# A change to a kernel

A Trainium2 kernel in raw Bass. Each change is traced through the code before it is run; then its result is given, and at the end why.

## The inputs

From the reference program:

~~~python
D_MODEL = 1024
BATCH = 1
SEQ = 256
DEPTH = 2
CHUNK = 64
N_META = 16
Q_BLOCK = 128
PAD = Q_BLOCK - N_META
N_A_LAYERS = DEPTH // 2
N_B_LAYERS = DEPTH - N_A_LAYERS
RMS_EPS = 1e-6
GN_EPS = 1e-5
ROPE_THETA = 10000.0
MASK_VALUE = -1e30
RET_HEADS = 4
RET_QK_DIM = D_MODEL // RET_HEADS
RET_V_DIM = 2 * D_MODEL // RET_HEADS
RET_IN = 2 * RET_HEADS * RET_QK_DIM + 2 * RET_HEADS * RET_V_DIM
MLA_HEADS = 8
MLA_NOPE = 128
MLA_ROPE = 64
MLA_V = 128
MLA_Q_RANK = 768
MLA_KV_RANK = 512
FFN_HIDDEN = ((8 * D_MODEL + 3 * 256 - 1) // (3 * 256)) * 256
DEPTH_2 = 1
H_A = 8
HD_A = 64
W_A = H_A * HD_A
MOBA_BLOCK = 256
MOBA_TOPK = 3
Q_CHUNK = 64
NUM_BUCKETS = 32
MAX_EXACT = NUM_BUCKETS // 2
MAX_DISTANCE = 128
H_B = 4
HD_B = 128
W_B = H_B * HD_B
CONV_K = 4
DN_CHUNK = 64
N_GROUPS = 4
EXPERTS_PER_GROUP = 8
TOPK_IN_GROUP = 2
D_FF_EXPERT = 256
D_IN = 3 * W_A + 4 * W_B + 2 * H_B + 2 * D_MODEL
N_MOD = 6
EPS = 1e-6
NEG = -1e30
_drawn_inputs = setup_inputs
def setup_inputs(seed=0):
    out = dict(first_inputs(seed))
    for name, value in second_inputs(seed + 1).items():
        if name != "x":
            out[name + "_2"] = value
    return out
def setup_inputs(seed=0):
    import zlib
    import numpy as np
    out = dict(_drawn_inputs(seed))
    spreads = {}
    factors = {'norm_mix_g': 3.749,
     'norm_ffn_g': 4.391,
     'ret_gn_g': 8.0,
     'mla_norm_kv_g': 8.0,
     'mla_kv_a_norm_g': 8.0,
     'mla_q_a_norm_g': 8.0,
     'rel_bias_2': 3.152,
     'final_norm_w_2': 7.78,
     'norm1_w_2': 8.0,
     'norm2_w_2': 4.781,
     'b_mod_2': 3.458,
     'onorm_w_2': 8.0,
     'b_rg_2': 8.0,
     'b_re_2': 23.304}
    for name, (base, spread) in spreads.items():
        noise = np.random.default_rng([zlib.crc32(name.encode()), seed]).standard_normal(out[name].shape)
        drawn = base * np.exp(spread * noise) if base else spread * noise
        out[name] = jnp.asarray(drawn.astype(out[name].dtype))
    for name, factor in factors.items():
        out[name] = (out[name] * factor).astype(out[name].dtype)
    return out
~~~

## The kernel

This version passes the check below. Parts that the changes do not touch are left out, as marked.

~~~python
import numpy as np
import concourse.bass as bass
from concourse import mybir
from concourse.alu_op_type import AluOpType as ALU
from contextlib import ExitStack
F32 = mybir.dt.float32
F32R = mybir.dt.float32r
I32 = mybir.dt.int32
ACT = mybir.ActivationFunctionType
AX = mybir.AxisListType
D = 1024
KD = 8
NMETA = 16
NX = 256
# ... lines 15 to 81 left out
    at, out = 0, {}
# ... lines 83 to 101 left out
NDEC = 656
# ... lines 103 to 106 left out
class Queue:
    def __init__(self, sem):
        self.sem, self.count, self.items, self.seen, self.clock = sem, 0, [], {}, 0.0
# ... lines 110 to 117 left out
    def wait_one(self, sem, n):
        self.clock = max(self.clock, WHEN.get((sem.name, n), 0.0) + 0.08)
        if self.seen.get(sem.name, 0) < n:
            self.seen[sem.name] = n
            self.items.append(lambda e: e.wait_ge(sem, n))
    def do(self, make, *after, cost=0.15):
        self.wait(*after)
        self.count += 1
        self.clock += cost
        WHEN[self.sem.name, self.count] = self.clock + 0.06
        self.items.append(lambda e: make(e).then_inc(self.sem, 1))
        return self.sem, self.count
# ... lines 130 to 147 left out
class Ring:
    busy = [0.0]
    def __init__(self, queue, sems):
        self.queue, self.sems, self.n = queue, sems, [0] * len(sems)
    def load(self, slot, out, in_, *after):
        self.n[slot] += 16
        sem, n = self.sems[slot], self.n[slot]
        self.queue.silent(lambda e: e.dma_start(out, in_).then_inc(sem, 16), *after)
        self.busy[0] = max(self.busy[0], self.queue.clock + 1.0) + width(out) * out.shape[0] * 4 / 360e3
        WHEN[sem.name, n] = self.busy[0] + 1.5
        return sem, n
# ... lines 159 to 162 left out
class Program:
    def __init__(self, nc, ctx, io):
        self.nc, self.ctx, self.io = nc, ctx, io
        self.sem = lambda name: ctx.enter_context(nc.semaphore(name))
        self.pe, self.act, self.dve, self.pool, self.sp = (Queue(self.sem(f"s_{n}")) for n in
                                                          ("pe", "act", "dve", "pool", "sp"))
        self.bank = [ctx.enter_context(nc.psum_tensor(f"bank{i}", [128, 512], F32)) for i in range(8)]
# ... lines 170 to 174 left out
        self.scratch_free = None
    def place(self, name, free, at, dtype=F32):
        size = 4
        for n in free:
            size *= n
        assert at % 32 == 0 and at >= SB0 and at + size <= SB1, (name, at, size)
        t = self.nc.alloc_sbuf_tensor_at(name, [128] + list(free), dtype, offset=at)
        return t, (at + size + 31) // 32 * 32
# ... lines 183 to 187 left out
    def now(self):
        return [(q.sem, q.count) for q in (self.pe, self.act, self.dve, self.pool)]
# ... lines 190 to 197 left out
    def tr(self, out, in_, ident, *after, last=False):
        f = lambda e: e.transpose(out, in_, ident)
        return self.pe.do(f, *after, cost=0.11) if last else self.pe.silent(f, *after, cost=0.11)
    def a(self, out, in_, func, *after, scale=1.0, bias=None, accum=None):
        kw = {"scale": scale}
        if bias is not None:
            kw["bias"] = bias
        if accum is not None:
            kw["accum_out"] = accum
        self.table(func)
        return self.act.do(lambda e: e.activation(out, in_, func, **kw), *after,
                           cost=0.1 + width(out) * 0.00083 + 0.09 * (bias is not None) + 0.09 * (not isinstance(scale, float)))
# ... lines 210 to 217 left out
    def stt(self, q, out, x, s, y, op0, op1, *after):
        return q.do(lambda e: e.scalar_tensor_tensor(out=out, in0=x, scalar=s, in1=y, op0=op0, op1=op1), *after,
                    cost=0.065 + min(width(out), 64) * 0.001 + width(out) * 0.00104)
# ... lines 221 to 229 left out
    def spawn(self, lane, *gens):
        for g in gens:
            self.lanes.setdefault(lane, []).append([g, None])
# ... lines 233 to 242 left out
    def step(self, lane):
        gens = self.lanes[lane]
        got = next(gens[0][0], "end")
# ... lines 246 to 259 left out
        for _ in range(STEPS[self.phase]):
# ... lines 261 to 276 left out
    def stream_init(self, at, nchunk):
# ... lines 278 to 288 left out
        self.raw_ring = Ring(self.sp, [self.sem(f"s_raw{i}") for i in range(NRAW + 2)])
# ... lines 290 to 338 left out
    def wide(self, banks, x, done):
        for k in range(len(x)):
# ... lines 341 to 345 left out
            for i, b in enumerate(banks):
# ... lines 347 to 351 left out
                got = self.mm(self.bank[b][:, :], hi[:, s], wl, False, end, last=True)
# ... lines 353 to 356 left out
    def group(self, bank, n, x, done):
        for k in range(len(x)):
            hi, lo, tok = self.wanted(x, k)
            end = k == len(x) - 1
            got = self.tile(bank, n, hi, lo, k == 0, end, self.bank_free[bank] if k == 0 else None, tok, last=end)
# ... lines 362 to 369 left out
    def groups(self, banks, n, x, done, at=None):
        toks = []
        for k in range(len(x)):
# ... lines 373 to 376 left out
            for b in banks:
                got = self.tile(b, n, hi, lo, k == 0, end, self.bank_free[b] if k == 0 else None, tok, last=end)
# ... lines 379 to 462 left out
def layer0(p):
    io, dve, pool, bank, free = p.io, p.dve, p.pool, p.bank, p.bank_free
    at = p.scratch
# ... lines 466 to 472 left out
    vraw, at = p.place("vraw", [4, NT], at)
    vtok, at = p.place("vtok", [3, 512], at)
    PT, at = p.place("PT", [NDEC], at)
    sg, at = p.place("sg", [4, NT], at)
    gm, at = p.place("gm", [2, NT], at)
    on, at = p.place("on", [3, 512], at)
    zt, at = p.place("zt", [2, NT], at)
    zh, at = p.place("zh", [16, NT], at, F32R)
    zl, at = p.place("zl", [16, NT], at, F32R)
# ... lines 482 to 491 left out
    st, at = p.place("bnst", [3, 6], at)
    mv, at = p.place("bnmv", [3, 2], at)
    rs, at = p.place("bnrs", [4, 3], at)
    sq, at = p.place("sq0", [NT], (at + 31) // 32 * 32)
    assert at <= SB1
    p.h_wait = None
    s_dec = Ring(p.sp, [p.sem("s_dec0"), p.sem("s_dec1")])
    s_cos = Ring(p.sp, [p.sem("s_cos")])
# ... lines 500 to 525 left out
        p.acc_free = done
# ... lines 527 to 535 left out
    zs = [None] * 16
# ... lines 537 to 552 left out
    def attention(hd, box):
# ... lines 554 to 568 left out
        pt = []
# ... lines 570 to 616 left out
        for i, (a, b) in enumerate(TILES):
            u = p.a(on[0:b - a, i, :], bank[ob[i]][0:b - a, :], ACT.Identity, t, z_done,
                    scale=rs[0:b - a, 1, i:i + 1], bias=rs[0:b - a, 3, i:i + 1])
# ... lines 620 to 690 left out
    dve, pool, bank, free = p.dve, p.pool, p.bank, p.bank_free
    layer = p.layer
    th, at = p.place(f"th{layer}", [KH, n], at, F32R)
    tl, at = p.place(f"tl{layer}", [KH, n], at, F32R)
    m1, at = p.place(f"m1_{layer}", [2, n], at)
    m3, at = p.place(f"m3_{layer}", [2, n], at)
    s1, at = p.place(f"s1_{layer}", [2, n], at)
    tp, at = p.place(f"tp{layer}", [2, n], at)
# ... lines 699 to 730 left out
        p.acc_free = [p.acc_free]
# ... lines 732 to 741 left out
def layer1(p, xq, xkv, norm):
    io, dve, pool, bank, free = p.io, p.dve, p.pool, p.bank, p.bank_free
    at = p.scratch
    ckvh, at = p.place("ckvh", [4, NT], at, F32R)
    ckvl, at = p.place("ckvl", [4, NT], at, F32R)
    cqh, at = p.place("cqh", [6, NX], at, F32R)
    cql, at = p.place("cql", [6, NX], at, F32R)
    ct, at = p.place("ct", [2, NT], at)
    kn, at = p.place("kn", [8, NT], at)
    kr, at = p.place("kr", [NT], at)
    xr, at = p.place("xr", [NT], at)
    yr, at = p.place("yr", [2, NT], at)
    vr = ct
    vt, at = p.place("vt", [3, 1024], at)
    qn, at = p.place("qn", [8, NX], at)
    qr, at = p.place("qr", [4, NX], at)
    R2, at = p.place("R2", [NT], at)
    sm, at = p.place("sm", [2, 416], at)
    ex, at = p.place("ex", [2, 416], at)
    mx, at = p.place("mx", [2, 8], at)
    pt1, at = p.place("pt1", [2, 384], at)
    pt0, _ = p.place("pt0", [2, NX], p.acc2_at)
# ... lines 764 to 767 left out
    tab, at = p.place("tab", [NTAB], at)
# ... lines 769 to 771 left out
    tab_in = Ring(p.sp, [p.sem("s_tab")]).load(0, tab[:, :], io["cst"][:, COFF["perm"]:COFF["perm"] + NTAB],
# ... lines 773 to 834 left out
    def values():
        for half in range(2):
            for hh in range(4):
# ... lines 838 to 846 left out
                if hh == 3:
                    p.need(lambda: ("R2", "col") in box, "norm")
                    for i, (a, b) in enumerate(TILES):
                        u = p.a(vt[0:b - a, i, 512 * half:512 * half + 512], bank[4 + i][0:b - a, :], ACT.Copy,
                                box[f"vt{i}"], box["R2", "col"][1],
                                scale=box["R2", "col"][0][0:b - a, i:i + 1])
# ... lines 853 to 870 left out
    def attend(h):
# ... lines 872 to 880 left out
        tm = []
# ... lines 882 to 888 left out
        for i, (o, n) in enumerate(((0, 144), (144, 272))):
            te.append(p.a(ex[:, i2, o:o + n], sm[:, i2, o:o + n], ACT.Exp, t, ptf[i2], scale=SC,
                          bias=mx[:, i2, 2 + i:3 + i], accum=mx[:, i2, 4 + i:5 + i]))
# ... lines 892 to 918 left out
    for pr in range(4):
# ... lines 920 to 944 left out
class Modulation:
    def __init__(self, p, at):
        self.p, self.step, self.limit = p, 0, MOD0
        self.bufs = []
# ... lines 949 to 951 left out
        self.out, at = p.place("msb", [512], at)
        self.ring = Ring(p.sp, [p.sem(f"s_wm{i}") for i in range(4)])
        self.inn, self.free, self.summed = {}, {}, None
        self.turned, self.hurry = 0, False
    def load(self, i):
        if i < self.limit and i not in self.inn:
            r, k = divmod(i, 8)
            c = r % 2 * (CW // 2)
            self.inn[i] = self.ring.load(i % 4, self.bufs[i % 4][:, :], self.p.io["wm"][r // 2 * 8 + k][:, c:c + CW // 2],
                                         self.free.get(i - 4), self.p.scratch_free)
# ... lines 962 to 967 left out
    def slabs(self):
        p = self.p
        bank = p.bank[7]
        while self.step < self.limit:
# ... lines 972 to 988 left out
            if k == 7:
# ... lines 990 to 995 left out
                if r % 2:
                    t = p.a(self.out[:, :], bank[:, :], ACT.Copy, t)
# ... lines 998 to 1012 left out
def bias_table(p, at):
    rb, at = p.place("rb", [8 + 768], at)
    row, at = p.place("brow", [384], at)
    s = Ring(p.sp, [p.sem("s_rb"), p.sem("s_rb2"), p.sem("s_skew")])
    t1 = s.load(0, rb[0:32, 0:8], p.io["relb"])
    t2 = s.load(1, rb[0:32, 8:776], p.io["onehot"])
    yield [t1, t2]
    t = p.mm(p.bank[7][0:8, 0:384], rb[0:32, 0:8], rb[0:32, 8:392], True, True, t1, t2, p.bank_free[7], last=True)
    t = p.stt(p.dve, row[0:8, :], p.bank[7][0:8, 0:384], 8.0, rb[0:8, 392:776], ALU.mult, ALU.add, t)
    p.bank_free[7] = [t]
    skew = p.io["skew"]
    src = row[0:8, :].unsqueeze(1).to_broadcast([8, 128, 384])
    p.skewed = s.load(2, bass.AP(tensor=skew.tensor, offset=0, ap=[[128 * 385, 8], [385, 128], [1, 384]]), src, t)
    p.outs.append(p.skewed)
def final_residual(p, ts):
# ... lines 1028 to 1031 left out
    def evac(m, b, tok):
# ... lines 1033 to 1035 left out
        na.add(hm, t, p.acc_free)
        read = na.read
        def then(u):
            xs[m] = (hi[:, m, :], lo[:, m, :], u)
            t = p.ts(p.dve, hm, hm, p.g("final_g")[:, m:m + 1], None, ALU.mult, None, u, read)
            nb.add(hm, t, p.acc_free)
# ... lines 1042 to 1047 left out
def modulation_columns(p):
# ... lines 1049 to 1057 left out
    def shift(*after):
        two = m[:, 0:8].unsqueeze(2).to_broadcast([128, 8, 2])
        w = p.a(hi[:, :, NX:NX + 2], two, ACT.Copy, *p.mod_done, *after)
        return p.tt(p.dve, lo[:, :, NX:NX + 2], two, hi[:, :, NX:NX + 2].bitcast(F32), ALU.subtract, w)
    p.shift = shift
def block2(p, xs, xd, na, nb):
    io, dve, pool, bank, free = p.io, p.dve, p.pool, p.bank, p.bank_free
    s0 = at = p.scratch
# ... lines 1066 to 1071 stand in the diff
    c0 = at
    pad, at = p.place("pad", [8, 260], at)
# ... lines 1074 to 1100 stand in the diff
    gates, _ = p.place("gates", [16, NX], p.xa_at)
    h1h, bt = p.place("h1h", [8, NX], p.xb_at, F32R)
    h1l, bt = p.place("h1l", [8, NX], bt, F32R)
    wba, bt = p.place("wba", [64], bt)
# ... lines 1105 to 1111 stand in the diff
        :, 0:128]
    box = {}
    R, Rp = rr[:, 0:NX], rr[:, NX:2 * NX]
    def factors():
        yield lambda: [na.last, nb.last] if nb.k == KD else None
        o = bank[7]
        for i, acc in enumerate((p.acc2, p.acc2, p.acc, p.acc)):
            d = p.mm(o[:, i:i + 1], acc[:, 128 * (i % 2):128 * (i % 2) + 128], p.ones[:, 0:1], True, True, na.last,
                     nb.last, free[7] if i == 0 else None, last=i == 3)
        p.acc_free = d
# ... lines 1122 to 1126 left out
        a = p.stt(dve, v[:, 0:2], v[:, 2:4], 1e-6, v[:, 0:2], ALU.mult, ALU.add, a, b)
        a = rsqrt(p, r, v, w, a)
        yield a
        for i in range(4):
            d = p.mm(o[:, 128 * i:128 * i + 128], r[:, i:i + 1].to_broadcast([128, 128]), p.ident, True, True, a,
                     free[7] if i == 0 else None, last=i == 3)
        box["RR"] = p.cp(dve, Rp, o[:, 0:NX], d, start)
        box["R"] = p.cp(dve, R, o[:, NX:2 * NX])
# ... lines 1135 to 1141 stand in the diff
    done = [0]
    def convolve(kind, i, e, x, c):
        s = e % 4
        ch = {1: 0, 0: 4, 2: 8}[kind] + i
        w = lambda j: conv[:, 12 * j + ch:12 * j + ch + 1]
        u = pad[:, e, :]
        out = vf[:, i, :] if kind == 2 else kq[:, 4 * kind + i, :]
        yield [x, t.get(("sd", s))]
        if c is not None:
            x = p.a(u[:, 3:3 + NX], u[:, 3:3 + NX], ACT.Identity, x, bias=c)
        y = p.a(out, u[:, 0:NX], ACT.Copy, x, start, scale=w(0))
# ... lines 1153 to 1155 left out
        z = p.stt(dve, out, u[:, 2:2 + NX], w(2), out, ALU.mult, ALU.add, z)
        z = t["pad", e] = p.stt(dve, out, u[:, 3:3 + NX], w(3), out, ALU.mult, ALU.add, z)
        y = p.a(sd[:, s, :], out, ACT.Tanh, z, scale=0.5)
        yield y
        z = p.stt(dve, out, sd[:, s, :], 1.0, out, ALU.add, ALU.mult, y, start)
# ... lines 1161 to 1163 left out
    def evac_conv(kind, i, b, tok, first=False):
# ... lines 1165 to 1170 left out
        if first:
            c = tk[:, 20, n:n + 1]
# ... lines 1173 to 1176 left out
        else:
            x = p.a(out, bank[b][:, 0:NX], ACT.Copy, tok, zero, t.get(("pad", e)))
            free[b] = [x]
            c = None
        p.spawn("conv%d" % (e % 4), convolve(kind, i, e, x, c))
    p.spawn("norms", d.normalise(0), d.normalise(1))
    p.spawn("scalars", d.scalars())
    for i in range(2):
        p.spawn(f"d{i}", d.tokens(i), d.matrices(i), d.inverse(i))
    p.spawn("scan", d.scan())
    p.groups([0, 1, 2, 3], NX + 2, xs, [lambda b, tok, i=i: evac_conv(0, i, b, tok, True) for i in range(4)])
    h1 = Parts(KD, "h10", "h11", "h12", "h13")
    tmp, _ = p.place("h1tmp", [4, NX], s0)
    def materialise(k):
        i = k % 4
        yield lambda: [box["RR"], xd[k]] if "RR" in box and xd[k] else None
        after = [xd[k], box.get(("sf", i)), start, box["RR"]]
        if i % 2:
            x = p.stt(dve, tmp[:, i, :], p.h[:, k, NMETA:NT], p.a1[:, k:k + 1], Rp, ALU.mult, ALU.mult, *after)
            yield x
            y = p.a(h1h[:, k, :], tmp[:, i, :], ACT.Identity, x, bias=p.modc[:, k:k + 1])
            yield y
            y = p.stt(dve, h1l[:, k, :], tmp[:, i, :], p.modc[:, k:k + 1], h1h[:, k, :].bitcast(F32), ALU.add,
                      ALU.subtract, y)
        else:
# ... lines 1202 to 1204 left out
            y = p.a(h1h[:, k, :], tmp[:, i, :], ACT.Copy, y)
# ... lines 1206 to 1209 left out
    for k in range(KD):
        p.spawn("h1%d" % (k % 4), materialise(k))
# ... lines 1212 to 1215 left out
    x = p.a(wbah[:, :], wba[:, :], ACT.Copy, win)
# ... lines 1217 to 1225 left out
    x = p.a(bas[0:8, :], out, ACT.Copy, x)
# ... lines 1227 to 1236 left out
        n[0] += 1
    def evac_z(i, b, tok):
        z = p.a(zs[:, i, :], bank[b][:, 0:NX], ACT.Tanh, tok, start, scale=0.5)
        t["z", i] = p.stt(dve, zs[:, i, :], zs[:, i, :], 1.0, bank[b][:, 0:NX], ALU.add, ALU.mult, z)
        free[b] = [t["z", i]]
    gt, dn = {}, {}
# ... lines 1243 to 1259 stand in the diff
    def evac_va(i, b, tok):
        dn["v", i] = p.a(vat[:, i, :], bank[b][:, :], ACT.Copy, tok, p.acc_free, box["R"], start)
        free[b] = [dn["v", i]]
    evacs = {"z": evac_z, "g": evac_gate, "q": lambda i, b, tok: evac_qk(("q", i), qa[:, i, :], b, tok),
             "k": lambda i, b, tok: evac_qk(("k", i), ka[:, i, :], b, tok)}
    for j, c in enumerate(ORDER):
# ... lines 1266 to 1274 left out
    def evac_b(i, b, tok):
        g = gates[:, 8 + i, :]
        half[i] = p.stt(dve, g, g, 1.0, bank[b][:, 0:NX], ALU.add, ALU.mult, tok, gt[8 + i])
        free[b] = [half[i]]
    def evac_a(i, b, tok):
        g = gates[:, i, :]
        x = p.stt(dve, g, g, 1.0, bank[b][:, 0:NX], ALU.add, ALU.mult, tok, gt[i])
        free[b] = [x]
        x = p.tt(pool, g, g, gates[:, 8 + i, :], ALU.add, x, half[i])
        p.spawn("ms", cut(i, x))
    def cut(i, x):
        yield x
        x = p.a(mh[:, i, :], gates[:, i, :], ACT.Copy, x)
        yield x
        x = p.tt(dve, ml[:, i, :], gates[:, i, :], mh[:, i, :].bitcast(F32), ALU.subtract, x)
        ms[i] = (mh[:, i, :], ml[:, i, :], x)
    for ups, evac in ((d.yb, evac_b), (ya, evac_a)):
        p.groups([0, 1, 2, 3], NX, ups, [lambda b, tok, i=i, evac=evac: evac(i, b, tok) for i in range(4)])
# ... lines 1293 to 1316 stand in the diff
            tx.append(p.a(sm[:, e, o:o + n], sm[:, e, o:o + n], ACT.Exp, t, scale=0.125,
                          bias=mx[:, e, 2 + i:3 + i], accum=mx[:, e, 4 + i:5 + i]))
        yield tx
        t = dve.do(lambda g: g.reciprocal(mx[:, e, 6:8], mx[:, e, 4:6]), *tx)
        te = []
        for i, (o, n) in enumerate(spans):
            te.append(p.ts(dve, sm[:, e, o:o + n], sm[:, e, o:o + n], mx[:, e, 6 + i:7 + i], None, ALU.mult,
                           None, t))
        yield te
# ... lines 1326 to 1338 stand in the diff
        if ("y", h ^ 1) in dn:
            ya[hp] = (yah[:, hp, :], yal[:, hp, :], [w, dn["y", h ^ 1]])
def heads(row, n):
    return row.unsqueeze(2).to_broadcast([128, 4, n])
def over(mat):
    return mat.unsqueeze(1).to_broadcast([128, 4, 128])
def four(ap):
    return ap.rearrange("p (h n) -> p h n", h=4)
class Delta:
# ... lines 1348 to 1352 left out
    def scalars(self):
        p, m, t = self.p, self.m, self.t
        dve, pool, bank, free, tk = p.dve, p.pool, p.bank, p.bank_free, m["tk"]
        c = lambda i: tk[:, i, :]
        c2 = lambda i: tk[:, i, :].rearrange("p (t h) -> p t h", t=2)
        small = lambda name: p.g(name).unsqueeze(1).to_broadcast([128, 2, 4])
        yield lambda: m["box"].get("ba")
        for i in range(2):
            a = p.tr(bank[7][:, 8 * i:8 * i + 8], m["bas"][0:8, 128 * i:128 * i + 128], p.ident[0:8, 0:8],
# ... lines 1362 to 1367 left out
        a3 = p.stt(dve, c(2), c(1), -1.0, c(1), ALU.mult, ALU.max, a2)
        b2 = p.a(c(3), c(2), ACT.Exp, a3, scale=-1.0)
        yield [b1, b2]
        a4 = p.ts(dve, c(0), c(0), 1.0, None, ALU.add, None, b1)
        t["beta"] = dve.do(lambda e: e.reciprocal(c(4), c(0)), a4)
# ... lines 1373 to 1376 left out
        a8 = dve.do(lambda e: e.reciprocal(c(8), c(5)), a5)
        a9 = p.tt(dve, c(7), c(7), c(8), ALU.mult, a7, a8)
        b4 = p.a(tk[:, 9, 0:4], p.g("alog"), ACT.Exp)
        yield [b3, b4]
        a10 = p.tt(dve, c(6), c(6), c(7), ALU.add, a9, b3)
        a11 = p.stt(dve, c(6), c(1), 0.0, c(6), ALU.max, ALU.add, a10)
        a12 = p.stt(dve, c2(10), c2(6), -1.0, tk[:, 9, 0:4].unsqueeze(1).to_broadcast([128, 2, 4]), ALU.mult,
                    ALU.mult, a11, b4)
# ... lines 1385 to 1389 left out
        p.mm(bank[7][:, 16:24], p.ones[0:64, :], tk[0:64, 10, :], True, True)
        x = p.mm(bank[6][:, 0:8], p.ones[64:128, :], tk[64:128, 10, :], True, True, free[6], last=True)
        x0 = p.cp(dve, tk[:, 12:15, :].rearrange("p a c -> p (a c)"), bank[7][:, 0:24], x)
        x1 = p.cp(dve, tk[:, 15, :], bank[6][:, 0:8])
# ... lines 1394 to 1396 left out
        t["gl"] = p.a(tk[:, 18:20, :], tk[:, 14:16, :], ACT.Exp)
# ... lines 1398 to 1400 left out
        self.beta, self.bG, self.ekd, self.gl = tk[:, 4, :], tk[:, 21, :], tk[:, 16, :], tk[:, 18:20, :]
        self.g, self.ng = tk[:, 10, :], tk[:, 11, :]
    def normalise(self, which):
        p, m, t = self.p, self.m, self.t
        dve, pool, bank, free = p.dve, p.pool, p.bank, p.bank_free
        kq, ss = m["kq"], m["ss"]
        for pair in range(2):
# ... lines 1408 to 1410 left out
            for e in range(2):
                i = 2 * pair + e
                ds.append(p.tt(pool, ss[:, e, :], kq[:, 4 * which + i, :], kq[:, 4 * which + i, :], ALU.mult, t["cv", which, i],
                               t.get(("ss", e))))
            yield ds
            col, x = self.lengths(b, ss, ds, 1.0, 4e-6)
            t["ss", 0] = t["ss", 1] = x
            yield x
            x = self.spread(b, col, x)
            for e in range(2):
                i = 2 * pair + e
                rr = bank[b][:, 256 * e:256 * e + 256]
                k = kq[:, 4 * which + i, :]
                if which:
                    d = p.stt(dve, k, k, 128.0 ** -0.5, rr, ALU.mult, ALU.mult, x)
                else:
                    d = p.tt(dve, k, k, rr, ALU.mult, x)
                t["kq", which, i] = d
            free[b] = [d]
    def lengths(self, b, ss, ds, a, c):
        p, t = self.p, self.t
        for i in range(4):
            x = p.mm(p.bank[b][:, i:i + 1], ss[:, i // 2, 128 * (i % 2):128 * (i % 2) + 128], p.ones[:, 0:1], True,
                     True, ds, p.bank_free[b] if i == 0 else None, last=i == 3)
        col = p.columns(12)
        x = p.ts(p.dve, col[:, 0:4], p.bank[b][:, 0:4], a, c, ALU.mult, ALU.add, x)
        p.bank_free[b] = [x]
        return col[:, 8:12], rsqrt(p, col[:, 8:12], col[:, 0:4], col[:, 4:8], x)
    def spread(self, b, col, *after):
        p = self.p
        for i in range(4):
# ... lines 1442 to 1447 stand in the diff
    def tokens(self, i):
        p, m, t = self.p, self.m, self.t
        dve, bank, free = p.dve, p.bank, p.bank_free
        yield lambda: [t["kq", 0, 3], t["bG"]] if ("kq", 0, 3) in t and "bG" in t else None
        b = 4 + i
        for h in range(4):
            x = p.tr(bank[b][:, 128 * h:128 * h + 128], m["kq"][:, h, 128 * i:128 * i + 128], p.ident,
                     t["kq", 0, h], free[b] if h == 0 else None, last=h == 3)
        c = slice(4 * i, 4 * i + 4)
        y = p.tt(dve, m["kbg"][:, i, :, :], four(bank[b][:, :]), heads(self.bG[:, c], 128), ALU.mult, x, t["bG"],
                 p.scratch_free)
        t["kd", i] = p.tt(dve, m["kd"][:, i, :, :], four(bank[b][:, :]), heads(self.ekd[:, c], 128), ALU.mult,
                          t["ekd"])
        t["kbg", i] = y
        free[b] = [t["kd", i]]
        yield lambda: t.get(("cv", 2, 3))
        for h in range(4):
            x = p.tr(bank[b][:, 128 * h:128 * h + 128], m["vf"][:, h, 128 * i:128 * i + 128], p.ident,
                     [t["cv", 2, j] for j in range(4)], free[b] if h == 0 else None, last=h == 3)
        t["vb", i] = p.stt(dve, m["vb"][:, i, :, :], four(bank[b][:, :]), 0.5,
                           heads(self.beta[:, 4 * i:4 * i + 4], 128), ALU.mult, ALU.mult, x, p.scratch_free)
        free[b] = [t["vb", i]]
    def matrices(self, i):
        p, m, t = self.p, self.m, self.t
        dve, pool, bank, free = p.dve, p.pool, p.bank, p.bank_free
        upper = m["mat"]("upper")
        kq, DD = m["kq"], four(m["DD"][:, :])
        s = slice(128 * i, 128 * i + 128)
        b4, b6 = 4 + i, 6 + i
        PT = m["PTd"]
        yield lambda: t["ng"] if ("cv", 1, 3) in t else None
        if "conv_done" not in m:
            m["conv_done"] = p.now()
            m["min"] = Ring(p.sp, [p.sem("s_masks")]).load(0, m["masks"][:, :], p.io["cst3"][:, 256:1280],
                                                           *m["conv_done"])
            p.router_in(m["conv_done"])
        for h in range(4):
            c = 4 * i + h
            o = bank[b4][:, 128 * h:128 * h + 128]
            p.mm(o, upper, self.g[:, c:c + 1].to_broadcast([128, 128]), True, False, t["ng"],
                 free[b4] if h == 0 else None)
            x = p.mm(o, self.ng[:, c:c + 1].to_broadcast([128, 128]), upper, False, True, last=h == 3)
        for h in range(4):
            y = p.mm(bank[b6][:, 128 * h:128 * h + 128], kq[:, h, s], kq[:, h, s], True, True, t["kq", 0, h],
                     free[b6] if h == 0 else None, last=h == 3)
        a = p.tt(dve, DD, four(bank[b4][:, :]), over(m["mat"]("m_lo")), ALU.add, x, t.get("DD"), m["conv_done"],
                 m["min"])
        a = p.a(m["DD"][:, :], m["DD"][:, :], ACT.Exp, a)
        b_ = p.stt(dve, PT[:, i, :, :], four(bank[b4][:, :]), -1.0, over(m["mat"]("m_up")), ALU.mult, ALU.add,
                   p.scratch_free)
        free[b4] = [b_]
        b_ = p.a(PT[:, i, :, :], PT[:, i, :, :], ACT.Exp, b_)
        a = p.tt(dve, m["N"][:, i, :, :], four(bank[b6][:, :]), DD, ALU.mult, a, y, p.scratch_free)
        free[b6] = [a]
        t["DD"] = a
        t["N", i] = p.tt(pool, m["N"][:, i, :, :], m["N"][:, i, :, :], heads(self.beta[:, 4 * i:4 * i + 4], 128),
                         ALU.mult, a)
        yield lambda: [b_, t["kq", 1, 3]] if ("kq", 1, 3) in t else None
        for h in range(4):
            y = p.mm(bank[b6][:, 128 * h:128 * h + 128], kq[:, h, s], kq[:, 4 + h, s], True, True,
                     [t["kq", 1, j] for j in range(4)], free[b6] if h == 0 else None, last=h == 3)
        t["PT", i] = p.tt(dve, PT[:, i, :, :], four(bank[b6][:, :]), PT[:, i, :, :], ALU.mult, y, b_)
        free[b6] = [t["PT", i]]
        for h in range(4):
            z = p.mm(bank[b4][:, 128 * h:128 * h + 128], self.g[:, 4 * i + h:4 * i + h + 1].to_broadcast(
                [128, 128]), upper, True, True, free[b4] if h == 0 else None, last=h == 3)
        z = p.a(m["eg"][:, i, :], bank[b4][:, :], ACT.Exp, z, p.scratch_free)
        free[b4] = [z]
        t["qg", i] = p.tt(pool, kq[:, 4:8, s], kq[:, 4:8, s], four(m["eg"][:, i, :]), ALU.mult, z, t["PT", i])
    def inverse(self, i):
        p, m, t = self.p, self.m, self.t
        dve, pool, bank, free = p.dve, p.pool, p.bank, p.bank_free
        N, T, Tt, Y, Bm = (m[n][:, i, :, :] for n in ("N", "T", "Tt", "Y", "Bm"))
        b4, b6 = 4 + i, 6 + i
        at = lambda b, h: bank[b][:, 128 * h:128 * h + 128]
# ... lines 1523 to 1530 left out
        for lev in (4, 8, 16, 32, 64):
# ... lines 1532 to 1537 left out
            if lev < 64:
                bt = p.tt(pool, Bm, N, over(m["mat"](f"lev{2 * lev}")), ALU.mult, x)
            yield y
            for h in range(4):
                z = p.mm(at(b4, h), T[:, h, :], Y[:, h, :], True, True, y, free[b4] if h == 0 else None, last=h == 3)
            for h in range(4 if lev < 64 else 0):
                x = p.mm(at(b6, h), Y[:, h, :], T[:, h, :], True, True, free[b6] if h == 0 else None, last=h == 3)
            b = p.tt(dve, Tt, Tt, four(bank[b4][:, :]), ALU.subtract, z)
            free[b4] = [b]
# ... lines 1547 to 1550 left out
        for h in range(4):
            x = p.mm(at(b4, h), Tt[:, h, :], m["vb"][:, i, h, :], True, True, a, b, t["vb", i],
                     free[b4] if h == 0 else None, last=h == 3)
# ... lines 1554 to 1556 left out
        t["U", i] = p.a(N, four(bank[b4][:, :]), ACT.Copy, x, bt)
        free[b4] = [t["U", i]]
        t["w", i] = p.cp(dve, Bm, four(bank[b6][:, :]), y)
        free[b6] = [t["w", i]]
    def scan(self):
        p, m, t = self.p, self.m, self.t
        dve, pool, bank, free = p.dve, p.pool, p.bank, p.bank_free
        U, wT, vn, kq, PT = m["N"], m["Bm"], m["Tt"], m["kq"], m["PTd"]
        state = (m["T"][:, 0, :, :], m["T"][:, 1, :, :])
        yield lambda: self.inverted()
        ready = self.inverted()
        s_in = None
        for n in range(4):
# ... lines 1570 to 1585 left out
            yield [v, t["qg", i], t["PT", i]]
            if n < 3:
                for h in range(4):
                    x = p.mm(bank[5][:, 128 * h:128 * h + 128], m["kd"][r, i, h, :], new[r, i, h, :], True, True, v,
                             t["kd", i], free[5] if h == 0 else None, last=h == 3)
# ... lines 1591 to 1595 left out
            for h in range(4):
                b = 6 + h // 2
                o = bank[b][:, 256 * (h % 2) + 64 * n:256 * (h % 2) + 64 * n + 64]
                if n:
                    p.mm(o, S[:, h, :], kq[:, 4 + h, c], True, False, t["qg", i])
                y = p.mm(o, new[r, i, h, :], PT[r, i, h, r], n == 0, True, v, t["PT", i], t["qg", i],
                         free[b] if n == 0 and h % 2 == 0 else None, last=h == 3)
        self.scanned = [v, y]
        for i in range(2):
            p.spawn(f"d{i}", self.output(i))
# ... lines 1606 to 1612 stand in the diff
        s = p.a(s2, bank[b][:, :].rearrange("p (h n) -> p h n", h=2), ACT.Square, self.scanned)
        yield s
# ... lines 1615 to 1625 stand in the diff
            self.yb[h] = (m["ybh"][:, h, :], m["ybl"][:, h, :], d2)
        free[b] = [d]
def router_in(p):
    p.wr, _ = p.place("wr6", [288], p.rv_at)
    p.c6, _ = p.place("c6", [200], p.xa_at + 16384)
    def load(after):
        ring = Ring(p.sp, [p.sem("s_wr"), p.sem("s_c6")])
        p.wr_in = ring.load(0, p.wr[:, :], p.io["wr"], after)
        p.c_in = ring.load(1, p.c6[:, :], p.io["cst6"], after)
    p.router_in = load
class Experts:
    def __init__(self, p):
        self.p = p
    def memory(self):
# ... lines 1640 to 1647 left out
        self.xr, _ = p.place("xr6", [4, NX], p.acc2_at)
# ... lines 1649 to 1651 left out
        at = p.xa_at
# ... lines 1653 to 1655 left out
        at = p.xb_at
# ... lines 1657 to 1662 left out
        self.S, A = p.place("S6", [2, 2, 256], A, F32R)
# ... lines 1664 to 1669 left out
        self.xs, _ = p.place("xs6", [1024], A)
# ... lines 1671 to 1677 left out
        self.ring = Ring(p.sp, [p.sem(f"s_we{i}") for i in range(len(slots))])
        self.inn, self.used = {}, {}
        self.next = 0
    def load(self, kinds, *after):
        n = len(self.slots)
        if self.next >= 96:
            return False
        s = self.next % n
        if self.slots[s][1] not in kinds:
            return False
        p, i = self.p, self.next
        self.inn[i] = self.ring.load(s, self.slots[s][0][:, :], p.io["we"][i],
                                     self.used[i - n] if i >= n else None, *after)
        self.next += 1
        return True
    def project(self, ms):
        p = self.p
        io, dve, pool, bank, free = p.io, p.dve, p.pool, p.bank, p.bank_free
# ... lines 1696 to 1701 left out
        for _ in range(8):
            self.load(("up",), *up)
        norm = Norm(p, p.acc, p.sq, NX, D, 1e-6)
        tr = {}
# ... lines 1706 to 1734 left out
        for _ in range(2):
# ... lines 1736 to 1751 left out
        dve, pool, bank, free = p.dve, p.pool, p.bank, p.bank_free
# ... lines 1753 to 1829 left out
    def run(self):
        p, v = self.p, self.v
        dve, pool, bank, free = p.dve, p.pool, p.bank, p.bank_free
# ... lines 1833 to 1843 left out
        def gather(q, ks):
            i = q % 2
            for k in ks:
# ... lines 1847 to 1852 left out
                if k % 2:
                    for j in (k - 1, k):
# ... lines 1855 to 1858 left out
                        else:
                            y = p.a(self.XT[:, j, :], o, ACT.Identity, x, reader.get("XT"),
                                    scale=p.a2[:, j:j + 1], bias=p.modc[:, 24 + j:25 + j])
# ... lines 1862 to 1894 left out
        self.order, self.at = (4, 5, 6, 7), 0
# ... lines 1896 to 1949 left out
        def scatter(pr, halves=(0, 1)):
# ... lines 1951 to 1966 left out
        for pr in range(16):
# ... lines 1968 to 1996 left out
    def rest(self):
# ... lines 1998 to 2002 left out
        p.pe, p.act, p.dve, p.pool, p.sp = (Queue(p.sem("s_rest_" + n)) for n in names)
# ... lines 2004 to 2006 left out
        p.pe, p.act, p.dve, p.pool, p.sp = main
# ... lines 2008 to 2013 left out
    def dense(self, ends, loads):
        p, v = self.p, self.v
        dve, pool, bank, free = p.dve, p.pool, p.bank, p.bank_free
# ... lines 2017 to 2021 left out
        for k in range(KD):
# ... lines 2023 to 2025 left out
            x = hd = p.a(h2[:, 256 * k:256 * k + 256], bank[4][:, 0:256], ACT.Identity, y, scale=p.a2[:, k:k + 1],
                         bias=p.modc[:, 24 + k:25 + k])
        ring = Ring(p.sp, [p.sem(f"s_rest_w{i}") for i in range(6)])
        last = ends
        for pr in range(16):
            got = [ring.load(j, w[j][:, :], p.io["we"][6 * pr + j], *last, *loads) for j in range(6)]
            for e in range(2):
                for t in range(2):
                    for k in range(KD):
                        x = p.mm(bank[4][:, :], h2[:, 256 * k + 128 * t:256 * k + 128 * t + 128],
                                 w[k // 2][:, 1024 * (k % 2) + 512 * e:1024 * (k % 2) + 512 * e + 512], k == 0, k == 7,
                                 hd, got, a, last=k == 7)
# ... lines 2038 to 2055 left out
    def tail(self):
        p, v = self.p, self.v
        io, dve, pool, bank, free = p.io, p.dve, p.pool, p.bank, p.bank_free
        done = self.scattered
        fw, at = p.place("fw", [1024], SB0)
        x3, at = p.place("x3", [2, 1024], at)
        ys, at = p.place("ys6", [2, 1024], at)
        ends = p.now()
        fw_in = Ring(p.sp, [p.sem("s_fwr")]).load(0, fw[:, :], bass.AP(tensor=io["fw"].tensor, offset=0,
# ... lines 2065 to 2078 left out
        ring = [p.sem(f"s_out{i}") for i in range(4)]
        for t in range(2):
            for half in range(2):
                s = slice(512 * half, 512 * half + 512)
                b = p.stt(dve, ys[:, t, s], x3[:, t, s], v("r4")[:, t:t + 1], fw[:, s], ALU.mult, ALU.mult, a, fw_in,
                          xs[t, half], sq)
                r = Ring(p.sp, [ring[2 * t + half]])
                p.outs.append(r.load(0, io["y"][128 * t:128 * t + 128, s], ys[:, t, s], b))
def program(nc, io, dump=None):
    with ExitStack() as ctx:
        p = Program(nc, ctx, io)
        at = p.stream_init(SB0, io["ws"].shape[0])
        p.h, at = p.place("h", [KD, NT], at)
# ... lines 2092 to 2103 left out
        p.vec, at = p.place("vec", [NV], at)
        cst, at = p.place("cst", [260], at)
        small, at = p.place("small", [88], at)
        p.cact, p.modc, p.fa = small[:, 0:8], small[:, 8:56], small[:, 56:64]
        p.a1, p.a2, p.g1h = small[:, 64:72], small[:, 72:80], small[:, 80:88]
        p.acc2_at = at
        p.acc2, at = p.place("acc2", [NX], at)
        p.sq2, at = p.place("sq2", [NX], at)
        p.R2, at = p.place("Rp", [NX], at)
        p.R, at = p.place("R", [NT], at)
        p.rv_at = at
# ... lines 2115 to 2120 stand in the diff
        p.scratch = at
        p.acc_free = None
        p.mod_done = [None] * 3
        p.g = lambda name: p.vec[:, VOFF[name]:VOFF[name] + dict(VEC)[name]]
        s_in = Ring(p.sp, [p.sem(f"s_in{i}") for i in range(5)])
        p.vec_in = s_in.load(0, p.vec[:, :], io["vec"])
        piece = lambda i, a, b: [s_in.load(i, p.h[:, a:b, :], io["h0"][:, a:b, :])] * (b - a)
# ... lines 2128 to 2131 left out
        p.cst_in = s_in.load(4, cst[:, :], io["cst"][:, 0:260])
        p.layer = 0
        xs, norm = layer0(p)
        p.scratch_free = p.now()
        p.phase = 1
        p.spawn("mod", bias_table(p, p.xb_at))
# ... lines 2138 to 2140 left out
        p.scratch_free = p.now()
# ... lines 2142 to 2144 left out
        p.scratch_free = p.now()
# ... lines 2146 to 2149 left out
        p.scratch_free = p.now()
# ... lines 2151 to 2159 left out
        p.sp.wait(*p.outs)
        block = ctx.enter_context(nc.Block())
        @block.sync
        def _(e):
            p.sp.run(e)
        @block.tensor
        def _(e):
            p.pe.run(e)
        @block.scalar
        def _(e):
            p.act.run(e)
        @block.vector
        def _(e):
            p.dve.run(e)
        @block.gpsimd
        def _(e):
# ... lines 2176 to 2294 left out
def kernel(**inputs):
# ... lines 2296 to 2299 left out
    io = {n: nc.dram_tensor(n, a.shape, F32, kind="ExternalInput").ap() for n, a in arrays.items()}
    io["skew"] = nc.dram_tensor("skew", (8 * 128 * 385,), F32, kind="Internal").ap()
    io["y"] = nc.dram_tensor("y", (NX, D), F32, kind="ExternalOutput").ap()
    program(nc, io)
    got = _run(nc, [arrays], core_ids=[0]).results[0]["y"]
    return got.reshape(1, NX, D)
~~~

## The check

Each version is built for the chip and then run in the instruction-level simulator with its race detector on. The run must end, and the outputs must be finite and agree with the reference within bounds. A version can fail by a data race, a semaphore race, a deadlock, NaN or inf, wrong values, a read of memory that it has not written, or a refusal by the build. The simulator fills memory that was never written with NaN and refuses most reads of bytes that still belong to an earlier tile. The race detector takes semaphore waits and drains, with what follows from them, as order. Queue order serves between TensorE's matmuls and transposes, except in the row-tile case below; on another engine it does not order a compute instruction's write after an earlier compute instruction's read, whatever the distance. It also counts as data races, when nothing orders them, two engines on one PSUM bank and 32-partition quadrant, reads included; two matmuls from different row tiles of one tiling mode into one bank and quadrant; and two Pool instructions in which different Q7 cores both read or both write the same 16 partitions, the cores being counted from each operand's start partition. A wait on an engine's compute instruction covers its earlier compute instructions. Most reads of SBUF or PSUM bytes last written under another tensor's name are refused, padding included.

## Change 1, to the kernel above

~~~diff
--- before.py
+++ after.py
@@ -1066,6 +1066,7 @@
     bufs = {}
     for n in ("vb", "kbg", "kd", "PTd", "N", "T", "Tt"):
         bufs[n], at = p.place(n, [2, 4, 128], at)
+    kq_at = at
     kq, at = p.place("kq", [8, NX], at)
     vf_at = at
     vf, at = p.place("vf", [4, NX], at)
@@ -1074,27 +1075,33 @@
     rr, at = p.place("rr", [2 * NX], at)
     sd, at = p.place("convt", [4, NX], at)
     Bm, ct = p.place("Bm", [2, 4, 128], c0)
-    y_at = ct
     Y, ct = p.place("Y", [2, 4, 128], ct)
-    d_at = ct
     DD, ct = p.place("DD", [512], ct)
     masks, ct = p.place("masks", [1024], ct)
     assert ct <= at
-    ss, at = p.place("ss", [2, NX], at)
+    eg_at = at
     eg, at = p.place("eg", [2, 512], at)
-    oss, _ = p.place("oss", [2, 2, NX], at - 4096)
     qa, at = p.place("qa", [4, NX], at)
     ka, at = p.place("ka", [4, NX], at)
     zs, at = p.place("zs", [4, NX], at)
-    cst, at = p.place("cst3", [256], at)
     tk, at = p.place("tk", [24, 8], at)
     mx, at = p.place("mxa", [2, 8], at)
-    bias, _ = p.place("bias", [8, NX], s0)
+    end_at = at
+    cst, at = p.place("cst3", [256], at)
+    ss, at = p.place("ss", [2, NX], at)
     vat, _ = p.place("vat", [2, 512], p.acc2_at)
-    sm, ct = p.place("sma", [2, 384], d_at)
-    pt, ct = p.place("pta", [2, 384], ct)
-    yah, _ = p.place("yah", [4, NX], y_at, F32R)
-    yal, _ = p.place("yal", [4, NX], vf_at, F32R)
+    sm, ct = p.place("sma", [2, 384], vf_at)
+    bias = [p.place("bias0", [NX], ct)[0]]
+    pt, ct = p.place("pta", [2, 384], kq_at)
+    bias.append(p.place("bias1", [NX], ct)[0])
+    ct = p.acc_at
+    for i in range(2):
+        b_, ct = p.place(f"bias{2 + i}", [NX], ct)
+        bias.append(b_)
+    yah, _ = p.place("yah", [4, NX], eg_at, F32R)
+    yal, _ = p.place("yal", [4, NX], end_at, F32R)
+    oT, _ = p.place("oT", [4, NX], s0)
+    oss, _ = p.place("oss", [2, 2, NX], s0 + 4096)
     ybh, _ = p.place("ybh", [4, NX], s0 + 12288, F32R)
     ybl, _ = p.place("ybl", [4, NX], s0 + 8192, F32R)
     bas, _ = p.place("bas", [NX], p.xa_at + 16 * NX * 4)
@@ -1105,7 +1112,7 @@
     wbah, bt = p.place("wbah", [64], bt, F32R)
     wbal, bt = p.place("wbal", [64], bt, F32R)
     start = p.scratch_free
-    ring = Ring(p.sp, [p.sem(f"s_b2{i}") for i in range(3)])
+    ring = Ring(p.sp, [p.sem(f"s_b2{i}") for i in range(2)])
     cin = ring.load(0, cst[:, :], io["cst3"][:, 0:256], start)
     win = ring.load(1, wba[:, :], io["wba"], start)
     mat = lambda name: (cst if C3OFF[name] < 256 else masks)[:, (C3OFF[name] + (0 if C3OFF[name] < 256 else -256)):][
@@ -1135,7 +1142,7 @@
         free[7] = [box["R"]]
     p.spawn("norm", factors())
     d = Delta(p, {"bas": bas, "box": box, "cin": cin, "masks": masks, "mat": mat, "kq": kq, "vf": vf, "ss": ss,
-                  "eg": eg, "oss": oss, "zs": zs, "tk": tk, "Bm": Bm, "Y": Y, "DD": DD, "ybh": ybh, "ybl": ybl, **bufs})
+                  "eg": eg, "oss": oss, "oT": oT, "zs": zs, "tk": tk, "Bm": Bm, "Y": Y, "DD": DD, "ybh": ybh, "ybl": ybl, **bufs})
     t = d.t
     conv = p.g("conv")
     zero = p.fill(pool, pad[:, :, 0:3], 0.0, start)
@@ -1243,17 +1250,12 @@
     def evac_gate(i, b, tok):
         gt[i] = p.a(gates[:, i, :], bank[b][:, 0:NX], ACT.Tanh, tok, scale=0.5)
         free[b] = [gt[i]]
-    def load_bias():
-        yield lambda: d.inverted()
-        dn["bias"] = ring.load(2, bias[:, :, :], bass.AP(tensor=io["skew"].tensor, offset=127,
-                                                         ap=[[384, 128], [128 * 385, 8], [1, 256]]),
-                               p.skewed, d.inverted())
     p.phase = 6
     p.later = {"moba0": MOBA, "moba1": MOBA, "d0": DLT, "d1": DLT, "scan": DLT}
     ya = Parts(4, "moba0", "moba1")
-    p.spawn("bias", load_bias())
+    biases = Ring(p.sp, [p.sem(f"s_bias{i}") for i in range(4)])
     for e in range(2):
-        p.spawn(f"moba{e}", moba(p, e, d, qa, ka, vat, bias, sm, mx, pt, yah, yal, ya, dn))
+        p.spawn(f"moba{e}", moba(p, e, d, qa, ka, vat, bias, biases, sm, mx, pt, yah, yal, ya, dn))
     def evac_qk(key, dst, b, tok):
         dn[key] = free[b] = p.a(dst, bank[b][:, 0:NX], ACT.Copy, tok, start)
         free[b] = [dn[key]]
@@ -1293,24 +1295,36 @@
         for i in range(4, 8):
             p.group(i % 4, NX, ups, lambda b, tok, evac=evac: evac(i, b, tok))
     p.drain("ms")
+    p.acc_free = p.now()
     return ms
-def moba(p, e, d, qa, ka, vat, bias, sm, mx, pt, yah, yal, ya, dn):
+def moba(p, e, d, qa, ka, vat, bias, biases, sm, mx, pt, yah, yal, ya, dn):
     dve, bank, free = p.dve, p.bank, p.bank_free
     b, r = 4 + e, slice(64 * e, 64 * e + 64)
     spans = ((0, 128), (128, 256))
     tr = pv = None
+    yield lambda: d.room()
+    room = d.room()
+    got = {}
+    def load(hp, *after):
+        if hp < 4:
+            i = 2 * (hp % 2) + e
+            src = bass.AP(tensor=p.io["skew"].tensor, offset=127 + (2 * hp + e) * 128 * 385, ap=[[384, 128], [1, 256]])
+            got[hp] = biases.load(i, bias[i][:, :], src, p.skewed, *after)
+    load(0, room, p.acc_free)
+    load(1, room, p.acc_free)
     for hp in range(4):
         h = 2 * hp + e
-        yield lambda: [dn["q", hp], dn["k", hp], dn["bias"]] if ("k", hp) in dn and "bias" in dn else None
+        yield lambda: [dn["q", hp], dn["k", hp], got[hp]] if ("k", hp) in dn else None
         p.mm(bank[b][:, 0:128], qa[r, hp, 0:128], ka[r, hp, 0:128], True, True, dn["q", hp], dn["k", hp], free[b])
         t = p.mm(bank[b][:, 128:384], qa[r, hp, 128:256], ka[r, hp, :], True, True, last=True)
         tm = []
         for i, (o, n) in enumerate(spans):
-            tm.append(dve.do(lambda g, o=o, n=n, i=i, h=h: g.tensor_tensor_reduce(
-                out=sm[:, e, o:o + n], in0=bank[b][:, o:o + n], in1=bias[:, h, 256 - n:256], scale=1.0,
-                scalar=-3e38, op0=ALU.add, op1=ALU.max, accum_out=mx[:, e, i:i + 1]), t, dn["bias"], tr,
-                d.inverted(), p.scratch_free))
+            tm.append(dve.do(lambda g, o=o, n=n, i=i, bh=bias[2 * (hp % 2) + e]: g.tensor_tensor_reduce(
+                out=sm[:, e, o:o + n], in0=bank[b][:, o:o + n], in1=bh[:, 256 - n:256], scale=1.0,
+                scalar=-3e38, op0=ALU.add, op1=ALU.max, accum_out=mx[:, e, i:i + 1]), t, got[hp], tr, room,
+                p.scratch_free))
         free[b] = [tm[1]]
+        load(hp + 2, tm[1])
         t = p.ts(dve, mx[:, e, 2:4], mx[:, e, 0:2], -0.125, None, ALU.mult, None, *tm)
         tx = []
         for i, (o, n) in enumerate(spans):
@@ -1326,13 +1340,13 @@
         p.tr(bank[b][:, 0:128], sm[:, e, 0:128], p.ident, te[0], free[b])
         p.tr(bank[b][:, 128:256], sm[:, e, 128:256], p.ident, te[1])
         tr = p.tr(bank[b][:, 256:384], sm[:, e, 256:384], p.ident, last=True)
-        ev = p.a(pt[:, e, :], bank[b][:, 0:384], ACT.Copy, tr, pv, d.inverted())
+        ev = p.a(pt[:, e, :], bank[b][:, 0:384], ACT.Copy, tr, pv, room)
         free[b] = [ev]
         yield lambda: [ev, dn["v", 0], dn["v", 1]] if ("v", 1) in dn else None
         p.mm(bank[b][r, 0:NX], vat[:, 0, 64 * h:64 * h + 64], pt[:, e, 0:256], True, False, ev, dn["v", 0], free[b])
         pv = p.mm(bank[b][r, 128:NX], vat[:, 1, 64 * h:64 * h + 64], pt[:, e, 256:384], False, True, dn["v", 1],
                   last=True)
-        u = p.a(yah[r, hp, :], bank[b][r, 0:NX], ACT.Copy, pv, d.inverted())
+        u = p.a(yah[r, hp, :], bank[b][r, 0:NX], ACT.Copy, pv, room)
         w = p.tt(dve, yal[r, hp, :], bank[b][r, 0:NX], yah[r, hp, :].bitcast(F32), ALU.subtract, u)
         free[b] = [w]
         dn["y", h] = w
@@ -1442,6 +1456,9 @@
             x = p.mm(p.bank[b][:, 128 * i:128 * i + 128], col[:, i:i + 1].to_broadcast([128, 128]), p.ident, True, True,
                      *after, p.bank_free[b] if i == 0 else None, last=i == 3)
         return x
+    def room(self):
+        names = [(n, i) for n in ("kd", "vb", "PT", "qg") for i in range(2)]
+        return [self.t[n] for n in names] if all(n in self.t for n in names) else None
     def inverted(self):
         t = self.t
         return [t["w", 0], t["w", 1], t["U", 0], t["U", 1]] if ("w", 0) in t and ("w", 1) in t else None
@@ -1606,7 +1623,7 @@
     def output(self, pr):
         p, m, t = self.p, self.m, self.t
         dve, pool, bank, free = p.dve, p.pool, p.bank, p.bank_free
-        oT, ss = m["kq"], m["ss"]
+        oT, oq = m["oT"], m["kq"]
         b, b4 = 6 + pr, 4 + pr
         yield self.scanned
         s2 = m["oss"][:, pr, :, :]
@@ -1615,11 +1632,11 @@
         col, x = self.lengths(b4, s2, [s], 4.0 / 128, 4e-6)
         yield x
         x = self.spread(b4, col, x)
-        y = p.a(oT[:, 4 + 2 * pr:6 + 2 * pr, :], bank[b4][:, :].rearrange("p (h n) -> p h n", h=2), ACT.Copy, x)
+        y = p.a(oq[:, 4 + 2 * pr:6 + 2 * pr, :], bank[b4][:, :].rearrange("p (h n) -> p h n", h=2), ACT.Copy, x)
         free[b4] = [y]
         for e in range(2):
             h = 2 * pr + e
-            d = p.stt(dve, oT[:, h, :], bank[b][:, 256 * e:256 * e + 256], p.g("onorm"), oT[:, 4 + h, :], ALU.mult,
+            d = p.stt(dve, oT[:, h, :], bank[b][:, 256 * e:256 * e + 256], p.g("onorm"), oq[:, 4 + h, :], ALU.mult,
                       ALU.mult, y)
             d2 = p.tt(pool, oT[:, h, :], oT[:, h, :], m["zs"][:, h, :], ALU.mult, d, t["z", h])
             d2 = p.split(m["ybh"][:, h, :], m["ybl"][:, h, :], oT[:, h, :], d2)
@@ -2115,6 +2132,7 @@
         at += 288 * 4
         p.col, at = p.place("col", [48], at)
         p.col_at = 0
+        p.acc_at = at
         p.acc, at = p.place("acc", [NT], at)
         p.sq, at = p.place("sq", [NT], at)
         p.ident, p.ones, p.sel4 = cst[:, 0:128], cst[:, 128:256], cst[:, 256:260]
~~~

### Trace

1. Diff, in order.
- Layout: `kq_at`, `eg_at` and `end_at` are added. `ss` moves behind `cst3`. `sm` goes to `vf_at`, `pt` to `kq_at`, `yah` to `eg_at` and `yal` to `end_at`. Four single-head bias tiles are added, along with `oT` at s0 and `oss` at s0+4096.
- `ring` has 2 semaphores, and `load_bias` goes. A `biases` ring of 4 semaphores comes.
- `p.acc_free = p.now()` is added at the end of block2.
- `moba` waits for `d.room()` instead of `d.inverted()`, and loads its bias head by head.
- `output` writes `oT` in its own bytes. `p.acc_at` is recorded.

2. Addresses, relative to s0. Seven buffers of 4096: vb 0, kbg 4096, kd 8192, PTd 12288, N 16384, T 20480, Tt 24576. kq is 28672..36864 and vf is 36864..40960. c0 is 40960, pad ends at 49280, rr at 51328, sd at 55424. Bm, Y, DD and masks end at 55296, so `assert ct <= at` holds. eg is 55424..59520, qa to 63616, ka to 67712, zs to 71808, tk to 72576, mx to 72640. cst3 runs to 73664 and ss to 75712, the same end as before. `yal` is 72640..76736, which is 1024 bytes past the old end. SB1 and p.scratch are left out, so this total cannot be formed. All starts are multiples of 32.

3. sm takes 3072 bytes, 36864..39936, and bias0 takes 39936..40960, which fills vf exactly. pt is 28672..31744 and bias1 is 31744..32768, exactly `kq[:, 0:4]`. bias2 and bias3 cover acc_at..+2048. acc (1088) and sq (1088) span 2176, so they stay inside.

4. Is vf dead when sm and bias0 are written? Its last printed readers are the transposes of `tokens`. `t["vb", i]` waits for their token x, and `room` holds both vb tokens. The convolution's ACT reads precede `("cv", 2, j)`, which those transposes wait for. Closed.

5. Is `kq[:, 0:4]` dead when pt and bias1 are written? Among its readers:
- the token transposes, closed by `t["kd", i]`;
- the `kq[:, h, s]` products and the `kq[:, h, s], kq[:, 4 + h, s]` products, both before `t["PT", i]`, whose wait y is the later PE token;
- the Pool squares of `normalise`, ahead of the lengths matmul and so of `t["kq", 0, h]`.

The printed scan lines read only `kq[:, 4 + h, c]`. `output` used to write kq 0..3, and now writes `oT`. Both ACT's pt write and the bias1 DMA wait for `room`.

6. yah over eg: eg is written by ACT and read by the Pool multiply `t["qg", i]`. `room` contains qg for both i, and `u` waits for `room`. oss, formerly there, has moved. Safe.

7. yal over cst3 and ss: `w` waits for `u`, which waits for `room`. ss is read by PE in `lengths`, before the normalised q that PT needs. cst3's `upper` is read last by the matmul behind eg, which precedes qg. Could the second matrix of cst3 serve `inverse`, now still running? C3OFF and the start of `inverse` are left out. The printed uses in `inverse` are the `lev` masks; masks holds eight matrices, enough for m_lo, m_up, five levels and one more. Nothing printed reads cst3 after qg.

8. bias2 and bias3 over acc and sq: the first load waits for `p.acc_free`, read when the generator resumes after `room`. By then `factors` has set it to d, the PE read of acc, which itself waits for `na.last` and `nb.last`. On the way out, every `ms` entry depends on the a-projection of every head, thus on every `w` and `tm`. `p.acc_free = p.now()` adds all four engines for the following Norm.

9. Bias loads by hand. For e=0, hp=0 goes to slot 0, hp=1 to slot 2, hp=2 to slot 0 and hp=3 to slot 2. For e=1 the slots are 1, 3, 1, 3. The load for hp+2 waits for `tm[1]`, a DVE instruction behind `tm[0]`, so both readers are covered. Semaphore values go 16 then 32, and `tm` of the first use has waited for 16 before the second DMA is issued. One DMA is in flight per semaphore, as the Trainium skill's DMA page asks. `load(4)` and `load(5)` fall out at `hp < 4`.

10. Source: head h starts at h·128·385, offset 127, row step 384. The old access pattern gives the same words for head h. The last word is 127+127·384+255 = 49150, below 49280. The `p.skewed` wait is kept. `bh` is bound as a default argument, so the late-run lambda takes the right tile, and `256 - n:256` is unchanged.

11. The removed `inverted()` waits also kept moba off banks 4 and 5 while `inverse` used them. Can they now collide? In moba, each write of bank[4+e] first waits for `free[b]`: scores to `tm[1]`, transposes to `ev`, and values to `w` (behind `u`). No yield lies between write and release in the printed lines. In `inverse`, z waits for `free[b4]` and `free[b4] = [b]` follows directly. The final product waits for it too and is released by `t["U", i]`. The first writes at the head of `inverse` and of each level are left out. Each printed section is atomic at trace time, so interleaving yields a chain of tokens.

12. Row tiles: for e=1 the score matmuls use partitions 64..127 and `inverse` uses all 128, both on bank 5. The Trainium skill's PSUM page makes different row tiles in one bank the software's duty to order; the check counts only those of one tiling mode, which these two are not. Each group starts behind `free[5]`, an ACT or DVE token after the previous group's last matmul. The second score matmul shares the first one's row tile. Accumulation never spans a release: the value pair is start then add, back to back.

13. Other uses of the old `inverted()` space: Y, DD and masks are no longer overlaid by sm, pt, yah or bias, and vb..Tt are no longer overlaid by bias. Starting moba early therefore leaves the inverse's operands intact.

14. oT over vb and oss over kbg: vb and kbg feed the U and w products on PE. `self.scanned` holds the last scan matmul, after those products. The Square waits for scanned; the oT write waits for y behind it. oss parts are 2048 each. ybl at 8192 and ybh at 12288 do not touch them. The oq copy goes into kq 4..7, whose scan readers are covered by scanned.

15. Deadlock on SP? A bias load waits only for tokens already issued when it is traced, so the trace order is an order in which every queue can advance. `room` returns None until all eight names exist, and nothing that produces them waits for moba's data; bank tokens are already issued ones.

16. Forecast: no printed line leaves a fault. The riskiest access is moba on banks 4 and 5 beside `inverse`, closed by `free[b]` on both sides. The next is yal over cst3, closed by `room` holding qg. What remains is the unseen SB1 margin for 1024 bytes and the hidden lines of `inverse`. A pass is expected.

Verdict before the run: it passes the check (chance of passing: 80 in 100).

### Result

The version passed the check.

## Why change 1 passed

A near version failed with a data race:

~~~text
RaceCondition: Single-core race (core 0)
READ(bias2_175) without proper synchronization with prior op WRITE(bias2_175) that updates s_bias2 to 16, but this READ only waited on s_bias2 >= 0. The prior op is SDMA packets on HWDGE queue of SP (qSPDynamicHW) engines 0,1,2,3,4,5,6,7,8,9,10,11,12,13,14,15 (#206 on engine 0).
Prior Instruction I-619 :  SP DMACopy out=[dt.float32@bias2_175_set:[[256, 128], [1, 256]]] in=[dt.float32@skew_set+98687:[[384, 128], [1, 256]]] queue=qSPDynamicHW mode=Copy oob_is_err=True cce_op=AluOpType.bypass single_packet=False ant_dge_precooked=True  update:S[s_bias2]+=16
[cut]
~~~

From that version to this one:

~~~diff
--- before.py
+++ after.py
@@ -1320,6 +1320,6 @@
         tm = []
         for i, (o, n) in enumerate(spans):
-            tm.append(dve.do(lambda g, o=o, n=n, i=i, h=h: g.tensor_tensor_reduce(
-                out=sm[:, e, o:o + n], in0=bank[b][:, o:o + n], in1=bias[2 * (hp % 2) + e][:, 256 - n:256], scale=1.0,
+            tm.append(dve.do(lambda g, o=o, n=n, i=i, bh=bias[2 * (hp % 2) + e]: g.tensor_tensor_reduce(
+                out=sm[:, e, o:o + n], in0=bank[b][:, o:o + n], in1=bh[:, 256 - n:256], scale=1.0,
                 scalar=-3e38, op0=ALU.add, op1=ALU.max, accum_out=mx[:, e, i:i + 1]), t, got[hp], tr, room,
                 p.scratch_free))
~~~

It could most easily have broken at the late-bound names. `do` stores `lambda e: make(e).then_inc(self.sem, 1)` and each queue runs it only after tracing, when the `moba` loop has ended with `hp` equal to 3. This version freezes the tile with `bh=bias[2 * (hp % 2) + e]` as a default argument, so the instruction reads the tile whose load `got[hp]` its wait names.

The near version wrote `in1=bias[2 * (hp % 2) + e][:, 256 - n:256]` inside the lambda and bound only `o`, `n`, `i` and `h`. Every trip then read `bias[2 + e]`, while the waits, fixed at trace time, still followed `got[hp]`. At hp=0, e=0 the reduce waits on s_bias0 but reads bias2. The message fits: the write is I-619 with source offset 98687 = 127 + 2·49280, head 2, the load of hp=1 into slot 2, and the read had waited only for `s_bias2 >= 0`. The reader's id is cut, so hp=0, e=0 is the likely pair.

The deciding rule is Python's closure rule, from the code, with the check's rule that only semaphore waits and drains order a read after a DMA. In this version the next load into a slot waits for `tm[1]`, so reuse is ordered too.

The trace in hindsight. The forecast was right. Step 10 decided it: "`bh` is bound as a default argument, so the late-run lambda takes the right tile". Step 9's slots and waits support it. Step 13 is false in "vb..Tt are no longer overlaid by bias": the old `bias` of [8, NX] at s0 spans 8192 bytes, so it covered only vb and kbg. For the same reason the step is false in saying that Y, DD and masks are no longer overlaid by bias: the old bias never reached them, and only sm, pt and yah did. Steps 2, 7, 11 and 14 rested partly on left-out lines: SB1, the users of cst3's second matrix, the start of `inverse`, and the readers of kbg. The pass settles that `place` accepts the extra 1024 bytes of yal and that the check found no race or stale read there; it settles nothing about the chip.

To carry over. When a change makes a deferred lambda choose its tile from a loop variable, check that the tile is bound when the lambda is created, because the semaphore wait beside it is already fixed then and a late lookup reads a tile that the wait does not cover.
